# A change to a kernel

A Trainium2 kernel in raw Bass. Each change is traced through the code before it is run; then its result is given, and at the end why.

## The inputs

From the reference program:

~~~python
D_MODEL = 1024
BATCH = 1
SEQ = 256
DEPTH = 1
DEC_BATCH = 1
DEC_SEQ = 64
PAST_LEN = 256
CHUNK = 64
EPS = 1e-6
MLSTM_HEADS = 4
MLSTM_HEAD_DIM = D_MODEL // MLSTM_HEADS
MLSTM_WIDTH = MLSTM_HEADS * MLSTM_HEAD_DIM
CONV_W = 4
GMLP_GROUPS = 4
GMLP_WIDTH = D_MODEL
GMLP_GROUP_DIM = GMLP_WIDTH // GMLP_GROUPS
GMLP_CHUNK = 128
N_MEM = 256
MEM_HEADS = 4
MEM_HEAD_DIM = D_MODEL // MEM_HEADS
MEM_WIDTH = MEM_HEADS * MEM_HEAD_DIM
N_BRANCH = 3
N_GROUPS = 4
EXPERTS_PER_GROUP = 8
N_EXPERTS = N_GROUPS * EXPERTS_PER_GROUP
TOP_K = 2
D_EXPERT = 256
IN_COLS = 4 * MLSTM_WIDTH + 2 * MLSTM_HEADS + 2 * GMLP_WIDTH + MEM_WIDTH + N_BRANCH * D_MODEL
kernel_name = "hybrid_mlstm_gmlp_memattn_hmoe_step"
~~~

The reference program's inputs, by name, type and shape:

~~~text
x_prompt: float32 [1, 256, 1024]
x_sample: float32 [1, 64, 1024]
mem_prompt: float32 [1, 256, 1024]
cache_mem_k: float32 [1, 1, 256, 4, 256]
cache_mem_v: float32 [1, 1, 256, 4, 256]
state_mlstm_C: float32 [1, 1, 4, 256, 256]
state_mlstm_n: float32 [1, 1, 4, 256]
state_mlstm_m: float32 [1, 1, 4]
state_mlstm_conv: float32 [1, 1, 3, 2048]
norm_mix_g: float32 [1, 1024]
w_in: float32 [1, 1024, 10248]
mlstm_i_b: float32 [1, 4]
mlstm_f_b: float32 [1, 4]
mlstm_conv_w: float32 [1, 4, 2048]
mlstm_conv_b: float32 [1, 2048]
mlstm_norm_g: float32 [1, 1024]
gmlp_norm_g: float32 [1, 1024]
gmlp_norm_b: float32 [1, 1024]
gmlp_w_s: float32 [1, 4, 128, 128]
gmlp_b_s: float32 [1, 4, 128]
mem_norm_g: float32 [1, 1024]
w_mem_k: float32 [1, 1024, 1024]
w_mem_v: float32 [1, 1024, 1024]
w_br_mlstm: float32 [1, 1024, 1024]
w_br_gmlp: float32 [1, 1024, 1024]
w_br_mem: float32 [1, 1024, 1024]
w_out: float32 [1, 1024, 1024]
norm_moe_g: float32 [1, 1024]
w_router_group: float32 [1, 1024, 4]
b_router_group: float32 [1, 4]
w_router_expert: float32 [1, 1024, 32]
b_router_expert: float32 [1, 32]
w_exp_gate: float32 [1, 32, 1024, 256]
w_exp_up: float32 [1, 32, 1024, 256]
w_exp_down: float32 [1, 32, 256, 1024]
norm_final_g: float32 [1024]
~~~

## The kernel

This version passes the check below. Parts that the changes do not touch are left out, as marked.

~~~python
import numpy as np
from contextlib import ExitStack
import concourse.bass as bass
from concourse import mybir
FP32 = mybir.dt.float32
FP32R = mybir.dt.float32r
I32 = mybir.dt.int32
U32 = mybir.dt.uint32
ALU = mybir.AluOpType
ACT = mybir.ActivationFunctionType
AX = mybir.AxisListType
D = 1024
KC = D // 128
TP, TS = 256, 64
T = TP + TS
TILES = [(0, 128), (128, 128), (256, 64)]
H, HD = 4, 256
CW = 4
NMEM = 256
G, EPG, DE = 4, 8, 256
E = G * EPG
EPS = 1e-6
QSCALE = HD ** -0.5
RING = 2
UW = 2048
RAWW = (CW - 1) + TP + (CW - 1) + TS
SRAW = CW - 1 + TP
CONVW = RAWW - (CW - 1)
WTW = TP + 128 + TS
SLOTS = 128
LEVELS = -(-T // SLOTS)
NS = 6
STREAM = []
# ... lines 34 to 38 left out
NU = len(STREAM)
AT = {what: u for u, what in enumerate(STREAM)}
NQ = 2 * KC
QK0, V0, O0, I0, F0, U0, GV0, MQ0, GATE0 = 0, 2048, 3072, 4096, 4100, 4104, 5128, 6152, 7176
P_MIX, P_MEM, P_MOE, P_HN, P_CW, P_CB, P_ALL = 0, 8, 16, 24, 32, 96, 112
def make_steps():
    units, steps = [], []
    def step(kind, *args, ring="ms", eng="D", **kw):
        steps.append(dict(kind=kind, args=args, ring=ring, eng=eng, **kw))
    def unit(*what):
        units.append(what)
        return len(units) - 1
# ... lines 51 to 103 left out
    def event():
        if events:
            f, h = events.pop(0)
            f(h)
# ... lines 108 to 112 left out
    def branch_out(b, w, ev=lambda: None):
        for u in range(4):
            ng = unit("w_in", GATE0 + b * D + u * 256)
            nb = unit(w, u * 256)
            for c in (2 * u, 2 * u + 1):
                step("gate", b, c, ring="pj", eng="A", unit=ng, last=c % 2 == 1)
            for c in (2 * u, 2 * u + 1):
                step("br", b, c, ring="pj", eng="D", unit=nb, last=c % 2 == 1)
                ev()
# ... lines 122 to 150 left out
STEPS, UNITS = make_steps()
NBANK = {"pj": 4, "ms": 4}
# ... lines 153 to 163 left out
def build_kernel(nc, ins, outs):
    I, O = ins, outs
    ctx = ExitStack()
    with ctx:
        def sb(name, shape, dt=FP32):
            return ctx.enter_context(nc.sbuf_tensor(name, shape, dt))
        def sem(name):
            return ctx.enter_context(nc.semaphore(name))
        place = [0]
        ARENA = 48544
        ARENA_AT = 229344 - 4 * ARENA
        arena = nc.alloc_sbuf_tensor_at("arena", [128, ARENA], FP32, offset=ARENA_AT, align_bytes=32)
        def rounded(name, off, *dims):
            return nc.alloc_sbuf_tensor_at(name, [128, *dims], FP32R, offset=ARENA_AT + 4 * off, align_bytes=32)
        def at(off, *dims):
            n = int(np.prod(dims))
            assert off + n <= ARENA, (off, n)
            v = arena[:, off:off + n]
            if len(dims) == 2:
                v = v.rearrange("p (a b) -> p a b", b=dims[1])
            elif len(dims) == 3:
                v = v.rearrange("p (a b c) -> p a b c", b=dims[1], c=dims[2])
            elif len(dims) == 4:
                v = v.rearrange("p (a b c d) -> p a b c d", b=dims[1], c=dims[2], d=dims[3])
            return v
        def region(n):
            place[0] += n
            return place[0] - n
# ... lines 192 to 194 left out
        XS = region(3 * D)
        xs_tm = at(XS, 3, D)
        h_tm = at(XS, 3, D)
        R_IG, R_F, R_AB, R_EX, R_LF, R_BC, R_A, R_M, R_MM = range(9)
# ... lines 199 to 204 left out
        ringw = at(RING0, RING, UW)
        SP0 = region(2 * 2 * UW)
        unit_r = [rounded(f"unit_r{k}", SP0 + k * 2 * UW, 2, UW) for k in range(2)]
# ... lines 208 to 217 left out
        def take(*dims):
            v = at(off[0], *dims)
            off[0] += int(np.prod(dims))
            return v
# ... lines 222 to 225 left out
        gv_tm = at(Q0, 3, D)
# ... lines 227 to 245 left out
        uT = oT
# ... lines 247 to 255 left out
        SLOT_AT = (XN0, BR0, Q0, Q0 + 2 * UW, RING0, SP0)
# ... lines 257 to 291 left out
        before = sb("before", [128, 128])
        onesr = sb("onesr", [4, TP])
        ones128 = sb("ones128", [128, 128])
        prT = sb("prT", [128, P_ALL])
        stT = sb("stT", [128, 56])
        ib = sb("ib", [H, 1])
        fb = sb("fb", [H, 1])
        m0c = sb("m0c", [H, 1])
        wr = sb("wr", [128, KC, G + E])
        wrb = sb("wrb", [G + E, 1])
        wif = sb("wif", [128, KC, 2 * H])
        bs = sb("bs", [1, H * 128])
        ws2 = sb("ws2", [128, 2 * H, 128])
        ws, wsT = ws2[:, 0:H, :], ws2[:, H:2 * H, :]
        nf_g = ws2[:, :, :].rearrange("p a b -> p (a b)")
        cols = sb("cols", [128, 3, 3, H])
        wbc = sb("wbc", [128, H, TS + 1])
        cvo = sb("cvo", [128, 2, (CW - 1) * 16])
        cvs = sb("cvs", [(CW - 1) * 16, 2, 128])
        ssx = sb("ssx", [128, 24])
        var = sb("var", [128, 24])
# ... lines 313 to 327 left out
        pj = ctx.enter_context(nc.psum_tensor("pj", [128, 4, 512], FP32))
        ms = ctx.enter_context(nc.psum_tensor("ms", [128, 4, 512], FP32))
        BANKS = {"pj": pj, "ms": ms}
        s_x, s_mem, s_par, s_par2, s_par3, s_ws = sem("x_loaded"), sem("mem_loaded"), sem("gate_params_loaded"), sem("rows_loaded"), sem("late_params_loaded"), sem("ws_loaded")
# ... lines 332 to 337 left out
        ready = {"pj": sem("pj_ready"), "ms": sem("ms_ready")}
        freed = {(r, e): sem(f"{r}_evacuated_{e}") for r in ("pj", "ms") for e in "AD"}
# ... lines 340 to 350 left out
        s_c0n, s_vones = sem("n0_placed"), sem("v_ones")
        s_st, s_hsq = sem("sT_ready"), sem("h_squared")
        s_c1out, s_s1out = sem("C1_prompt_out"), sem("C1_sample_out")
        s_c1s = sem("C1_sample_ready")
        s_hn = sem("h_scaled")
        s_mix, s_wsT = sem("gate_used"), sem("wsT_masked")
        s_gng, s_gnd, s_gvout = sem("gn_loaded"), sem("gv_normed"), sem("gv_out")
        s_nfg, s_gm = sem("nf_g_loaded"), sem("moe_g_loaded")
        s_lgx, s_lge, s_route, s_pone = sem("router_arg"), sem("router_exp"), sem("routed"), sem("expert_weights_split")
        s_hnh, s_hnl = sem("hn_high"), sem("hn_rest")
        u_hi, u_lo = sem("unit_high_part"), {"D": sem("unit_rest_first_half"), "P": sem("unit_rest_second_half")}
        s_xnh, s_xnl, s_mnh, s_mnl = sem("xn_high"), sem("xn_rest"), sem("mn_high"), sem("mn_rest")
        s_avh, s_hTh, s_hTl = sem("attention_high"), sem("heads_high"), sem("heads_rest")
        s_uh, s_ul, s_mixh, s_mixl = sem("u_high"), sem("u_rest"), sem("mixture_high"), sem("mixture_rest")
        m_full = [sem(f"expert_unit_full{i}") for i in range(NS)]
        m_hi, m_lo, m_used = sem("unit_high"), sem("unit_rest"), sem("unit_used")
        m_onehot, m_gather, m_xg = sem("token_onehots"), sem("gathered"), sem("x_copied")
# ... lines 368 to 376 left out
        NPJ, NMS = len(_ring_steps["pj"]), len(_ring_steps["ms"])
        def done(*name):
            s = _by_name[name]
            return freed[s["ring"], s["eng"]], s["evacuated"]
        def until(engine, semaphore, value):
            if not isinstance(value, int) or value > 0:
                engine.wait_ge(semaphore, value)
        def loaded(lv, u):
            return m_full[u % NS], 32 * (u // NS + 1) + 32 * (NU // NS) * lv
        def bank_of(s):
            return BANKS[s["ring"]][:, s["at"] % 4, :]
        @block.sync
        def _(sp):
# ... lines 390 to 396 left out
            sp.dma_start(prows[P_CW:P_CW + 64, :], I["mlstm_conv_w"][0].rearrange("j (c p) -> (j c) p", p=128)).then_inc(s_par2, 16)
            sp.dma_start(prows[P_CB:P_CB + 16, :], I["mlstm_conv_b"][0, :].rearrange("(c p) -> c p", p=128)).then_inc(s_par2, 16)
            sp.dma_start(srows[0:48, :], I["state_mlstm_conv"][0, 0].rearrange("j (c p) -> (j c) p", p=128)).then_inc(s_par2, 16)
            sp.dma_start(srows[48:56, :], I["state_mlstm_n"][0, 0].rearrange("h (c p) -> (h c) p", p=128)).then_inc(s_par2, 16)
            for n, (name, col) in enumerate(UNITS):
                if n >= RING:
                    for e in "DP":
                        sp.wait_ge(u_lo[e], n - RING + 1)
                src = I[name][0, :, col:col + 256].rearrange("(k p) n -> p k n", p=128)
                sp.dma_start(ringw[:, n % RING, :].rearrange("p (k n) -> p k n", n=256), src).then_inc(unit_full[n % RING], 16)
            def load_unit(lv, u):
                x, part = STREAM[u]
                if isinstance(lv, int) and u < NS:
                    if u == 0:
                        sp.wait_ge(*done("gate", 1, 7))
                    elif u == 1:
                        sp.wait_ge(*done("br", 0, 7))
                    elif u == 2:
                        sp.wait_ge(*done("br", 1, 7))
                        sp.wait_ge(s_gvout, 16)
                    elif u == 4:
                        for e in "DP":
                            sp.wait_ge(u_lo[e], len(UNITS))
                else:
                    sp.wait_ge(m_used, NU * lv + u - NS + 1)
                if u == NS - 1:
                    sp.wait_ge(m_gather, NQ * (lv + 1))
                dst = raw_w[u % NS]
                if part == "D":
                    for k in range(2):
                        sp.dma_start(dst[:, k * D:(k + 1) * D], I["w_exp_down"][0, x, k * 128:(k + 1) * 128, :]).then_inc(m_full[u % NS], 16)
                else:
                    k0 = 0 if part == "A" else 4
                    for j, name in enumerate(("w_exp_gate", "w_exp_up")):
                        src = I[name][0, x].rearrange("(p k) n -> p k n", k=KC)[:, k0:k0 + 4, :]
                        sp.dma_start(dst[:, j * D:(j + 1) * D].rearrange("p (k n) -> p k n", n=DE), src).then_inc(m_full[u % NS], 16)
# ... lines 433 to 446 left out
        def _(pe):
            mm, tr = nc.tensor.matmul, nc.tensor.transpose
            def project(s, out_rows, out_cols, pairs):
                for k, (l, r) in enumerate(pairs):
                    last = mm(bank_of(s)[0:out_rows, 0:out_cols], l, r, start=k == 0, stop=k == len(pairs) - 1)
                return last
            PARTS = ((0, 0), (0, 1), (1, 0))
            def project_parts(s, out_rows, out_cols, pairs):
                return project(s, out_rows, out_cols, [pairs(k, p, q) for k in range(KC) for p, q in PARTS])
            for s in STEPS:
# ... lines 457 to 459 left out
                if s["at"] >= 4:
                    prev = _ring_steps[s["ring"]][s["at"] - 4]
                    pe.wait_ge(freed[s["ring"], prev["eng"]], prev["evacuated"])
                b = bank_of(s)
                if s["ring"] == "pj":
                    n = s["unit"]
                    for e in "DP":
                        pe.wait_ge(u_lo[e], n + 1)
                    w = unit_r[n % RING][:, :, :].rearrange("p a (k n) -> p a k n", n=256)
                if kind in ("mq", "qk", "o", "u", "gate", "br"):
                    c = a[-1]
                    src = xn_r
                    if kind == "mq":
                        pe.wait_ge(s_xnl, 3)
# ... lines 474 to 609 left out
                    pe.wait_ge(s_hn, 4 * i + 4)
                    for j in range(4):
                        last = tr(b[:, j * 128:j * 128 + n], h_tm[0:n, i, (4 * half + j) * 128:(4 * half + j + 1) * 128], ident[0:n, 0:n])
                elif kind == "sp":
                    c, = a
                    g = c // 2
                    pe.wait_ge(s_par3, 16 * 5)
                    pe.wait_ge(s_gnd, 3)
                    pe.wait_ge(s_wsT, 1)
                    for i, (t0, n) in enumerate(TILES):
                        mm(b[:, t0:t0 + n], gv_tm[0:n, i, c * 128:c * 128 + 128], wsT[0:n, g, 0:n], start=True, stop=False)
                        last = mm(b[:, t0:t0 + n], ones128[0:1, :], bs[0:1, g * 128:g * 128 + n], start=False, stop=True)
                elif kind == "hnT":
                    i, half = a
                    n = TILES[i][1]
                    pe.wait_ge(s_xs, 5 + i + 1)
                    for j in range(4):
                        last = tr(b[:, j * 128:j * 128 + n], xs_tm[0:n, i, (4 * half + j) * 128:(4 * half + j + 1) * 128], ident[0:n, 0:n])
                elif kind == "router":
                    pe.wait_ge(*done("hnT", 2, 0))
                    pe.wait_ge(*done("hnT", 2, 1))
                    pe.wait_ge(s_par3, 16 * 5)
                    last = project(s, G + E, T, [(wr[:, k, :], hnT[:, k, :]) for k in range(KC)])
                elif kind == "lgt":
                    pe.wait_ge(*done("router"))
                    for i, (t0, n) in enumerate(TILES):
                        last = tr(b[0:n, i * (G + E):(i + 1) * (G + E)], lgT[0:G + E, t0:t0 + n], ident[0:G + E, 0:G + E])
                elif kind == "ranks":
# ... lines 638 to 646 left out
            def gather(lv):
                until(pe, m_add, 6 * G * lv)
                until(pe, m_yl, 2 * G * lv)
                pe.wait_ge(m_onehot, 3 * lv + 3)
                pe.wait_ge(s_hnl, 3 * lv + 3)
                for q in range(NQ):
                    c, part = q // 2, q % 2
                    if q >= 4:
                        pe.wait_ge(m_xg, NQ * lv + q - 3)
                    for i in range(3):
                        last = mm(gather_banks[q % 4], hn_r[:, part, i, c, :], og[:, i, :, :].rearrange("p g s -> p (g s)"), start=i == 0, stop=i == 2)
                    last.then_inc(m_gather, 1)
            def slot_weights(lv):
                pe.wait_ge(s_pone, 1)
                until(pe, m_htl, E * lv)
                for g in range(G):
                    for part in range(2):
                        for i in range(3):
                            last = mm(ms[:, 0, g * EPG:(g + 1) * EPG], og[:, i, g, :], pone_r[:, part, i, g * EPG:(g + 1) * EPG],
                                      start=g + part + i == 0, stop=part + i == 3, skip_group_check=True)
                last.then_inc(m_comb, 1)
            def onehots_T(lv, g):
                if g >= 2:
                    pe.wait_ge(m_ohT, G * lv + g - 1)
                for i in range(3):
                    last = tr(ms[:, 2 + g % 2, i * 128:(i + 1) * 128], og_f[:, i, g, :], ident[:, :])
                last.then_inc(m_tr, 1)
# ... lines 674 to 689 left out
            def hidden_T(lv, x):
                pe.wait_ge(m_hid, E * lv + x + 1)
                until(pe, m_htl, E * lv + x - 1)
                if x < 2:
                    pe.wait_ge(m_combined, lv + 1)
                for c in range(2):
                    last = tr(ms[:, x % 2, c * 128:c * 128 + 128], hid[:, x % 2, c * 128:c * 128 + 128], ident[:, :])
                last.then_inc(m_ht, 1)
            def down(lv, x):
                u, e = AT[x, "D"], x % EPG
                pe.wait_ge(m_lo, NU * lv + u + 1)
                pe.wait_ge(m_htl, E * lv + x + 1)
                if e == 0:
                    until(pe, m_yl, 2 * (G * lv + x // EPG))
                for half in range(2):
                    for c in range(2):
                        for m, (xp, wp) in enumerate(PARTS):
                            last = mm(pj[:, 2 + half, :], hidT[:, x % 2, xp, c, :], w_r[u % NS][:, wp, c * D + half * 512:c * D + half * 512 + 512],
                                      start=e == 0 and c + m == 0, stop=e == EPG - 1 and c == 1 and m == 2)
                last.then_inc(m_used, 1)
            def scatter(lv, g, o):
                i, half = o // 2, o % 2
                gg = G * lv + g
                if o == 0:
                    pe.wait_ge(m_yl, 2 * gg + 2)
                    pe.wait_ge(m_ohT, G * (lv + 1))
                    until(pe, m_add, 6 * gg)
                elif o >= 2:
                    pe.wait_ge(m_add, 6 * gg + o - 1)
                for part in range(2):
                    last = mm(ms[:, 2 + half, :], ohT[:, g, i * 128:(i + 1) * 128], yo[:, part, half * 512:half * 512 + 512], start=part == 0, stop=part == 1)
                last.then_inc(m_scatter, 1)
# ... lines 722 to 749 left out
        def _(act):
            af = nc.scalar.activation
            chained = [0]
            def link(ins):
                chained[0] += 1
                ins.then_inc(achain, 1)
                act.wait_ge(achain, chained[0])
# ... lines 757 to 762 left out
            act.wait_ge(s_x, 48)
            for i, (t0, n) in enumerate(TILES):
                af(xs_tm[0:n, i, :], x_tm[0:n, i, :], ACT.Square, accum_out=ssx[0:n, i:i + 1]).then_inc(s_ss, 1)
            act.wait_ge(s_mem, 32)
            for i in range(2):
                af(mnT[:, 4 * i:4 * i + 4, :].rearrange("p a b -> p (a b)"), mem_tm[:, i, :], ACT.Square, accum_out=ssx[:, 3 + i:4 + i]).then_inc(s_ss, 1)
            act.dma_start(bs[:, :], I["gmlp_b_s"][0].rearrange("(a g) t -> a (g t)", a=1)).then_inc(s_par3, 16)
            act.dma_start(ws[:, :, :], I["gmlp_w_s"][0].rearrange("g t s -> t g s")).then_inc(s_ws, 16)
            act.dma_start(wr[:, :, 0:G], I["w_router_group"][0].rearrange("(k p) n -> p k n", p=128)).then_inc(s_par3, 16)
            act.dma_start(wr[:, :, G:G + E], I["w_router_expert"][0].rearrange("(k p) n -> p k n", p=128)).then_inc(s_par3, 16)
            act.dma_start(wrb[0:G, :], I["b_router_group"][0, :].rearrange("(h a) -> h a", a=1)).then_inc(s_par3, 16)
            act.dma_start(wrb[G:G + E, :], I["b_router_expert"][0, :].rearrange("(h a) -> h a", a=1)).then_inc(s_par3, 16)
            act.wait_ge(s_var, 1)
            af(sd[:, 0:5], var[:, 0:5], ACT.Sqrt).then_inc(s_sd, 1)
            def unit_first_part(n):
                act.wait_ge(unit_full[n % RING], 16 * (n // RING + 1))
                if n >= RING:
                    act.wait_ge(ready["pj"], _last_use[n - RING] + 1)
                af(unit_r[n % RING][:, 0, :], ringw[:, n % RING, :], ACT.Copy).then_inc(u_hi, 1)
            unit_first_part(0)
            unit_first_part(1)
            def unit_high(lv, u):
                act.wait_ge(*loaded(lv, u))
                af(w_r[u % NS][:, 0, :], raw_w[u % NS], ACT.Copy).then_inc(m_hi, 1)
            def hn_high(i):
                n = TILES[i][1]
                af(hn_r[0:n, 0, i, :, :], xs_tm[0:n, i, :].rearrange("t (p k) -> t k p", k=KC), ACT.Copy).then_inc(s_hnh, 1)
            def silu(c):
                act.wait_ge(s_conv, c + 1)
                af(qkT[:, c, 0:TP], cvb[:, c % 2, 0:TP], ACT.Silu)
                af(qkT[:, c, TP:T], cvb[:, c % 2, SRAW:SRAW + TS], ACT.Silu).then_inc(s_silu, 1)
            for s in STEPS:
                kind, a = s["kind"], s["args"]
# ... lines 796 to 881 left out
                elif kind == "heads_done":
# ... lines 883 to 885 left out
                    act.wait_ge(*done("c1", 3, 1, 1))
                    act.dma_start(gn_g, I["gmlp_norm_g"][0, :].partition_broadcast(128)).then_inc(s_gng, 16)
                    act.dma_start(gn_b, I["gmlp_norm_b"][0, :].partition_broadcast(128)).then_inc(s_gng, 16)
                elif kind == "gv":
                    u, i = a
                    n = TILES[i][1]
                    af(gv_tm[0:n, i, u * 256:u * 256 + 256], b[0:n, 0:256], ACT.Gelu_apprx_tanh).then_inc(free, 1)
                elif kind == "hT" and a[1] == 1:
                    i = a[0]
                    t0, n = TILES[i]
                    act.wait_ge(*done("hT", i, 1))
                    if i == 0:
                        act.wait_ge(*done("br", 2, 7))
                    af(br_r[:, 0, :, t0:t0 + n], oT[:, :, t0:t0 + n], ACT.Copy).then_inc(s_hTh, 1)
                elif kind == "sp":
                    c, = a
                    act.wait_ge(*done("sp", c))
                    if c == 0:
                        act.wait_ge(s_c1out, 32 * H)
                        act.wait_ge(s_s1out, 32 * H)
                    af(u_r[:, 0, c, :], uT[:, c, :], ACT.Copy).then_inc(s_uh, 1)
                elif kind == "br" and a[0] == 1:
                    c = a[1]
                    act.wait_ge(s_mix, 16 + c + 1)
                    af(mix_r[:, 0, c, :], mixT[:, c, :], ACT.Copy).then_inc(s_mixh, 1)
                elif kind == "u":
                    if a[0] == 0:
                        act.wait_ge(s_hTl, 3)
                    af(uT[:, a[0], :], b[:, 0:T], ACT.Gelu_apprx_tanh).then_inc(free, 1)
                    if a[0] == 1:
                        act.wait_ge(s_var, 3)
                        af(sd[:, 17:20], var[:, 17:20], ACT.Sqrt).then_inc(s_sd, 1)
                elif kind == "res" and a == (0, 0):
                    act.wait_ge(*done("br", 1, 7))
                    act.dma_start(gm_g, I["norm_moe_g"][0, :].partition_broadcast(128)).then_inc(s_gm, 16)
                    act.dma_start(nf_g, I["norm_final_g"].partition_broadcast(128)).then_inc(s_nfg, 16)
                    act.wait_ge(s_gvout, 16)
                elif kind == "res" and a == (1, 0):
                    unit_high(0, 0)
                    unit_high(0, 1)
                elif kind == "res" and a[0] == 3:
                    i = a[1]
                    n = TILES[i][1]
                    if i == 0:
                        act.wait_ge(*done("hT", 2, 1))
                        af(sd[:, 23:24], var[:, 23:24], ACT.Sqrt)
                    act.wait_ge(*done("res", 3, i))
# ... lines 933 to 951 left out
            def x_copy(lv, q):
                act.wait_ge(m_gather, NQ * lv + q + 1)
                af(xg[:, q // 2, q % 2, :], gather_banks[q % 4], ACT.Copy).then_inc(m_xg, 1)
            def silu_gate(lv, x):
                act.wait_ge(m_used, NU * lv + AT[x, "B"] + 1)
                until(act, m_hid, E * lv + x - 1)
                af(sgh[:, x % 2, :], pj[:, x % 2, 0:DE], ACT.Silu).then_inc(m_silu, 1)
            def hidden_high(lv, x):
                act.wait_ge(m_ht, E * lv + x + 1)
                if x >= 2:
                    act.wait_ge(m_used, NU * lv + AT[x - 2, "D"] + 1)
                af(hidT[:, x % 2, 0, :, :].rearrange("p a b -> p (a b)"), ms[:, x % 2, 0:DE], ACT.Copy).then_inc(m_hth, 1)
            def onehots_T(lv, g):
                act.wait_ge(m_tr, G * lv + g + 1)
                af(ohT[:, g, :], ms[:, 2 + g % 2, 0:384], ACT.Copy).then_inc(m_ohT, 1)
            def y_high(lv, g):
                act.wait_ge(m_used, NU * lv + AT[EPG * g + EPG - 1, "D"] + 1)
                until(act, m_scatter, 6 * (G * lv + g))
                for half in range(2):
                    af(yo[:, 0, half * 512:half * 512 + 512], pj[:, 2 + half, :], ACT.Copy).then_inc(m_yh, 1)
# ... lines 972 to 1009 left out
        def _(dve):
            v = nc.vector
            chained = [0]
            def link(ins):
                chained[0] += 1
                ins.then_inc(dchain, 1)
                dve.wait_ge(dchain, chained[0])
            def refine(k, c0, c1):
                dve.wait_ge(s_sd, k)
                link(v.reciprocal(rs[:, c0:c1], sd[:, c0:c1]))
                link(v.tensor_tensor(nt[:, c0:c1], rs[:, c0:c1], rs[:, c0:c1], ALU.mult))
                link(v.tensor_tensor(nt[:, c0:c1], nt[:, c0:c1], var[:, c0:c1], ALU.mult))
                link(v.tensor_scalar(nt[:, c0:c1], nt[:, c0:c1], -0.5, 1.5, ALU.mult, ALU.add))
                link(v.tensor_tensor(rs[:, c0:c1], rs[:, c0:c1], nt[:, c0:c1], ALU.mult))
# ... lines 1024 to 1035 left out
            def token_onehots():
                for i in range(3):
                    v.tensor_tensor(og[:, i, :, :], slotno[:, :].unsqueeze(1).to_broadcast([128, G, SLOTS]),
                                    key[:, i, :].unsqueeze(2).to_broadcast([128, G, SLOTS]), ALU.is_equal).then_inc(m_onehot, 1)
            def hn_rest(lv, i):
                n = TILES[i][1]
                dve.wait_ge(s_hnh, 3 * lv + i + 1)
                v.tensor_tensor(hn_r[0:n, 1, i, :, :], xs_tm[0:n, i, :].rearrange("t (p k) -> t k p", k=KC), hn_r[0:n, 0, i, :, :], ALU.subtract).then_inc(s_hnl, 1)
            def unit_second_part(n):
                dve.wait_ge(u_hi, n + 1)
                v.tensor_tensor(unit_r[n % RING][:, 1, 0:UW // 2], ringw[:, n % RING, 0:UW // 2], unit_r[n % RING][:, 0, 0:UW // 2], ALU.subtract).then_inc(u_lo["D"], 1)
            def rest(dst, x, high, count, value, signal):
                dve.wait_ge(count, value)
                v.tensor_tensor(dst, x, high, ALU.subtract).then_inc(signal, 1)
            def unit_rest(lv, u):
                dve.wait_ge(m_hi, NU * lv + u + 1)
                v.tensor_tensor(w_r[u % NS][:, 1, :], raw_w[u % NS], w_r[u % NS][:, 0, :], ALU.subtract).then_inc(m_lo, 1)
            def heads_rest(i):
                t0, n = TILES[i]
                rest(br_r[:, 1, :, t0:t0 + n], oT[:, :, t0:t0 + n], br_r[:, 0, :, t0:t0 + n], s_hTh, i + 1, s_hTl)
            for s in STEPS:
# ... lines 1057 to 1079 left out
                elif kind == "gi":
                    dve.wait_ge(s_par, 16 * 4)
                    v.tensor_scalar(rows[0:H, R_IG, :], b[0:H, 0:T], ib[:, 0:1], None, ALU.add).then_inc(free, 1)
                elif kind == "gf":
                    v.tensor_scalar(rows[0:H, R_F, :], b[0:H, 0:T], fb[:, 0:1], None, ALU.add).then_inc(free, 1)
                    dve.wait_ge(*done("gf"))
                    v.scalar_tensor_tensor(rows[0:H, R_AB, :], rows[0:H, R_F, :], -1.0, rows[0:H, R_F, :], ALU.mult, ALU.max).then_inc(s_g1, 1)
# ... lines 1087 to 1184 left out
                elif kind == "c1" and a[1] == 1:
# ... lines 1186 to 1188 left out
                    if dk == 0:
                        dve.wait_ge(s_c0[h % 2], 16 * (h // 2 + 1))
                        dve.wait_ge(s_c0n, max(h, 1))
                    v.scalar_tensor_tensor(c1s[:, dk, 0:HD + 1], C0[:, h % 2, dk, 0:HD + 1], wbc[:, h, TS:TS + 1], b[:, 0:HD + 1], ALU.mult, ALU.add).then_inc(free, 1)
                    if dk == 1 and h < 2:
                        dve.wait_ge(*done("c1", h, 1, 1))
                        v.tensor_copy(C0[:, h, :, HD:HD + 1], stT[:, 52 + 2 * h:54 + 2 * h].unsqueeze(2)).then_inc(s_c0n, 1)
                elif kind == "heads_done":
                    dve.wait_ge(s_hsq, 12)
                    v.tensor_scalar(var[:, 5:17], ssx[:, 5:17], 1.0 / HD, EPS, ALU.mult, ALU.add).then_inc(s_var, 1)
                    refine(2, 5, 17)
                    for i, (t0, n) in enumerate(TILES):
# ... lines 1201 to 1211 left out
                        c = 4 * half + j
                        ins = v.scalar_tensor_tensor(oT[:, c, t0:t0 + n], b[:, j * 128:j * 128 + n], prT[:, P_HN + c:P_HN + c + 1], oT[:, c, t0:t0 + n], ALU.mult, ALU.mult)
                    ins.then_inc(free, 1)
                elif kind == "gv_norm":
                    heads_rest(2)
                    dve.wait_ge(*done("gv", 3, 2))
                    for i, (t0, n) in enumerate(TILES):
                        for q in range(2):
                            ins = v.bn_stats(bst[0:n, i, 6 * q:6 * q + 6], gv_tm[0:n, i, 512 * q:512 * q + 512])
                        link(ins)
                        link(v.bn_aggr(bag[0:n, i, :], bst[0:n, i, :]))
                        ins = v.tensor_scalar(var[0:n, 17 + i:18 + i], bag[0:n, i, 1:2], EPS, None, ALU.add)
                    ins.then_inc(s_var, 1)
                elif kind == "u" and a[0] in (3, 5, 7):
# ... lines 1226 to 1228 left out
                    for i, (t0, n) in list(enumerate(TILES))[a[0] // 2 - 1:a[0] // 2]:
                        link(v.tensor_scalar(gv_tm[0:n, i, :], gv_tm[0:n, i, :], bag[0:n, i, 0:1], rs[0:n, 17 + i:18 + i], ALU.subtract, ALU.mult))
                        link(v.tensor_tensor(gv_tm[0:n, i, :], gv_tm[0:n, i, :], gn_g[0:n, :], ALU.mult))
                        v.tensor_tensor(gv_tm[0:n, i, :], gv_tm[0:n, i, :], gn_b[0:n, :], ALU.add).then_inc(s_gnd, 1)
                elif kind == "sp":
                    c, = a
                    dve.wait_ge(*done("u", c))
                    v.tensor_tensor(uT[:, c, :], uT[:, c, :], b[:, 0:T], ALU.mult).then_inc(free, 1)
                    for j in range(max(c - 1, 0), c if c < 7 else 8):
                        rest(u_r[:, 1, j, :], uT[:, j, :], u_r[:, 0, j, :], s_uh, j + 1, s_ul)
                elif kind == "br":
                    br, c = a
                    dve.wait_ge(*done("gate", br, c))
                    k = 8 * (2, 0, 1).index(br) + c
# ... lines 1243 to 1246 left out
                    else:
                        v.tensor_tensor(sg[:, k % 2, :], b[:, 0:T], sg[:, k % 2, :], ALU.mult).then_inc(free, 1)
                        dve.wait_ge(*done("br", br, c))
                        v.tensor_tensor(mixT[:, c, :], mixT[:, c, :], sg[:, k % 2, :], ALU.add).then_inc(s_mix, 1)
                        if br == 1:
                            for j in range(max(c - 1, 0), c if c < 7 else 8):
                                rest(mix_r[:, 1, j, :], mixT[:, j, :], mix_r[:, 0, j, :], s_mixh, j + 1, s_mixl)
                elif kind == "res":
                    u, i = a
                    n = TILES[i][1]
                    v.tensor_tensor(x_tm[0:n, i, u * 256:u * 256 + 256], x_tm[0:n, i, u * 256:u * 256 + 256], b[0:n, 0:256], ALU.add).then_inc(free, 1)
                    if (u, i) == (1, 0):
                        unit_rest(0, 0)
                        unit_rest(0, 1)
                    if u == 3:
                        dve.wait_ge(s_ss, 6 + i)
                        c = 20 + i
                        v.tensor_scalar(var[:, c:c + 1], ssx[:, c:c + 1], 1.0 / D, EPS, ALU.mult, ALU.add).then_inc(s_var, 1)
                        refine(4 + i, c, c + 1)
                        if i == 0:
# ... lines 1267 to 1272 left out
                elif kind == "router":
                    v.memset(hn_r[64:128, :, 2, :, :].bitcast(FP32), 0.0)
                    v.memset(lg, 0.0)
                    v.memset(group8, -3.0e38)
                    for i in range(3):
                        hn_rest(0, i)
                    dve.wait_ge(s_par3, 16 * 5)
                    dve.wait_ge(ready["ms"], s["at"] + 1)
                    v.tensor_scalar(lgT[0:G + E, :], bank_of(s)[0:G + E, 0:T], wrb[:, 0:1], None, ALU.add).then_inc(freed["ms", "D"], 1)
                elif kind == "lgt":
                    v.tensor_copy(lg[:, 0:2, :].rearrange("p a b -> p (a b)"), b[:, 0:2 * (G + E)])
                    v.tensor_copy(lg[0:64, 2, :], b[0:64, 2 * (G + E):3 * (G + E)]).then_inc(free, 1)
                    dve.wait_ge(*done("lgt"))
# ... lines 1286 to 1293 left out
                    dve.wait_ge(s_const, 2)
                    v.tensor_tensor(ohg, iog[:, :, :], gid.to_broadcast([128, 3, G]), ALU.is_equal).then_inc(s_route, 1)
                    v.tensor_tensor(expo[:, :, 0:G], lg[:, :, 0:G], gmax[:, :, 0:1].to_broadcast([128, 3, G]), ALU.subtract)
                    dve.wait_ge(s_route, 1)
# ... lines 1298 to 1303 left out
                    link(ins)
                    v.tensor_tensor(expo[:, :, G:G + 1], emax[:, :, 1:2], emax[:, :, 0:1], ALU.subtract).then_inc(s_lgx, 1)
                elif kind == "ranks":
                    link(v.scalar_tensor_tensor(key, b[:, 0:3 * G].rearrange("p (i g) -> p i g", g=G), 1.0, ohg, ALU.add, ALU.mult))
# ... lines 1308 to 1336 left out
            def hidden(lv, x):
                dve.wait_ge(m_silu, E * lv + x + 1)
                until(dve, m_ht, E * lv + x - 1)
                v.scalar_tensor_tensor(hid[:, x % 2, :], pj[:, x % 2, DE:2 * DE], comb[:, x:x + 1], sgh[:, x % 2, :], ALU.mult, ALU.mult).then_inc(m_hid, 1)
            def hidden_rest(lv, x):
                dve.wait_ge(m_hth, E * lv + x + 1)
                v.tensor_tensor(hidT[:, x % 2, 1, :, :].rearrange("p a b -> p (a b)"), ms[:, x % 2, 0:DE], hidT[:, x % 2, 0, :, :].rearrange("p a b -> p (a b)"),
                                ALU.subtract).then_inc(m_htl, 1)
            def y_rest(lv, g):
                for half in range(2):
                    dve.wait_ge(m_yh, 2 * (G * lv + g) + half + 1)
                    cols_ = slice(half * 512, half * 512 + 512)
                    v.tensor_tensor(yo[:, 1, cols_], pj[:, 2 + half, :], yo[:, 0, cols_], ALU.subtract).then_inc(m_yl, 1)
            def add_result(lv, g, o):
                i, half = o // 2, o % 2
                n = TILES[i][1]
                dve.wait_ge(m_scatter, 6 * (G * lv + g) + o + 1)
                x_ = x_tm[0:n, i, half * 512:half * 512 + 512]
                v.tensor_tensor(x_, x_, ms[0:n, 2 + half, :], ALU.add).then_inc(m_add, 1)
# ... lines 1356 to 1383 left out
            with dve.Fori(1, LEVELS) as lv:
                with dve.If(need >= lv):
                    dve.wait_ge(m_scatter, 6 * G * lv)
                    v.tensor_scalar(key, key, -float(SLOTS), None, ALU.add).then_inc(t_key, 1)
                    v.memset(hn_r[64:128, :, 2, :, :].bitcast(FP32), 0.0)
                    dve.wait_ge(t_key, lv)
# ... lines 1390 to 1395 left out
            dve.wait_ge(s_ss, 11)
            v.tensor_scalar(var[:, 0:3], ssx[:, 0:3], 1.0 / D, EPS, ALU.mult, ALU.add).then_inc(s_var, 1)
            refine(7, 0, 3)
            dve.wait_ge(s_nfg, 16)
# ... lines 1400 to 1402 left out
        def _(pool):
            g = nc.gpsimd
            pchain = ctx.enter_context(nc.semaphore("pool_chain"))
            chained = [0]
            def link(ins):
                chained[0] += 1
                ins.then_inc(pchain, 1)
                pool.wait_ge(pchain, chained[0])
# ... lines 1411 to 1420 left out
            g.affine_select(out=sel[0:H, :, :], in_=sel[0:H, :, :], compare_op=ALU.not_equal, fill=1.0, base=0, pattern=[[-1, H], [0, 128]], channel_multiplier=1).then_inc(s_const, 1)
            pool.wait_ge(s_const, 2)
            def load_cache_k(h):
                pool.dma_start(cmk[:, h % 2, :, :], I["cache_mem_k"][0, 0, :, h, :].rearrange("(j p) d -> p j d", p=128)).then_inc(s_cachek[h % 2], 16)
            def load_cache_v(h):
                pool.dma_start(cmv[:, h % 2, :, :], I["cache_mem_v"][0, 0, :, h, :].rearrange("(j p) d -> p j d", p=128)).then_inc(s_cachev[h % 2], 16)
            def unit_second_part(n):
                pool.wait_ge(u_hi, n + 1)
                g.tensor_tensor(unit_r[n % RING][:, 1, UW // 2:], ringw[:, n % RING, UW // 2:], unit_r[n % RING][:, 0, UW // 2:], ALU.subtract).then_inc(u_lo["P"], 1)
            def load_state(h):
                pool.dma_start(C0[:, h % 2, :, 0:HD], I["state_mlstm_C"][0, 0, h].rearrange("(k p) e -> p k e", p=128)).then_inc(s_c0[h % 2], 16)
            for h in range(2):
                load_cache_k(h)
                load_cache_v(h)
            unit_second_part(0)
            unit_second_part(1)
            for s in STEPS:
                kind, a = s["kind"], s["args"]
                if kind == "bc":
                    h, = a
                    pool.wait_ge(s_wexp, h + 1)
                    for c0, n in ((0, 128), (256, 128), (384, 64)):
                        g.affine_select(out=wt[0:n, h, c0:c0 + n], in_=wt[0:n, h, c0:c0 + n], compare_op=ALU.is_ge, fill=0.0, base=0,
                                        pattern=[[1, n]], channel_multiplier=-1).then_inc(s_wt, 1)
                elif kind == "wsT":
                    pool.wait_ge(*done("wsT"))
                    g.affine_select(out=wsT[:, :, :], in_=wsT[:, :, :], compare_op=ALU.is_ge, fill=0.0, base=0,
                                    pattern=[[0, H], [1, 128]], channel_multiplier=-1).then_inc(s_wsT, 1)
                elif kind == "cols":
                    pool.wait_ge(s_g3, 1)
                    pool.dma_start(O["mlstm_m_prompt"][0, 0, :].rearrange("(h a) -> h a", a=1), rows[0:H, R_MM, TP - 1:TP]).then_inc(s_mout, 16)
                    pool.dma_start(O["mlstm_m_sample"][0, 0, :].rearrange("(h a) -> h a", a=1), rows[0:H, R_MM, T - 1:T]).then_inc(s_mout, 16)
                elif kind == "paramsync":
# ... lines 1454 to 1477 left out
                elif kind == "c1" and a[2] == 1:
# ... lines 1479 to 1481 left out
                    pool.dma_start(C[0, 0, h].rearrange("(k p) e -> p k e", p=128), src[:, :, 0:HD]).then_inc(out, 16)
                    pool.dma_start(n[0, 0, h].rearrange("(k p a) -> p k a", p=128, a=1), src[:, :, HD:HD + 1], allow_slow_non_contiguous=True).then_inc(out, 16)
                    if seq == 1 and h < 2:
                        load_state(h + 2)
                elif kind == "u" and a[0] == 7:
                    pool.wait_ge(s_gnd, 3)
                    pool.dma_start(O["gmlp_v_sample"][0, 0], gv_tm[0:64, 2, :]).then_inc(s_gvout, 16)
                if s["ring"] == "pj" and s["last"] and s["unit"] + RING < len(UNITS):
                    unit_second_part(s["unit"] + RING)
            pool.wait_ge(s_nfg, 16)
            pool.wait_ge(s_mout, 32)
            pool.wait_ge(s_memout, 64)
            pool.wait_ge(s_cvout, 32)
            pool.wait_ge(s_c1out, 32 * H)
            pool.wait_ge(s_s1out, 32 * H)
            pool.wait_ge(s_gvout, 16)
INS = ["x_prompt", "x_sample", "mem_prompt", "cache_mem_k", "cache_mem_v", "state_mlstm_C", "state_mlstm_n", "state_mlstm_m", "state_mlstm_conv",
# ... lines 1499 to 1501 left out
OUTS = [("y_prompt", (1, TP, D)), ("y_sample", (1, TS, D)), ("mem_k_prompt", (1, 1, NMEM, H, HD)), ("mem_v_prompt", (1, 1, NMEM, H, HD)),
# ... lines 1503 to 1505 left out
def kernel(**inputs):
# ... lines 1507 to 1510 left out
    for name in INS:
        a = np.ascontiguousarray(inputs[name])
        arrays["in_" + name] = a
        ins[name] = nc.dram_tensor("in_" + name, a.shape, mybir.dt.from_np(a.dtype), kind="ExternalInput").ap()
    for name, shape in OUTS:
        outs[name] = nc.dram_tensor("out_" + name, shape, FP32, kind="ExternalOutput").ap()
# ... lines 1517 to 1520 left out
~~~

## The check

Each version is built for the chip and then run in the instruction-level simulator with its race detector on. The run must end, and the outputs must be finite and agree with the reference within bounds. A version can fail by a data race, a semaphore race, a deadlock, NaN or inf, wrong values, a read of memory that it has not written, or a refusal by the build. The simulator fills memory that was never written with NaN and refuses most reads of bytes that still belong to an earlier tile.

## Change 1, to the kernel above

~~~diff
--- before.py
+++ after.py
@@ -300,7 +300,8 @@
         wr = sb("wr", [128, KC, G + E])
         wrb = sb("wrb", [G + E, 1])
         wif = sb("wif", [128, KC, 2 * H])
-        bs = sb("bs", [1, H * 128])
+        bsT = sb("bsT", [128, H, T])
+        spb = sb("spb", [128, T])
         ws2 = sb("ws2", [128, 2 * H, 128])
         ws, wsT = ws2[:, 0:H, :], ws2[:, H:2 * H, :]
         nf_g = ws2[:, :, :].rearrange("p a b -> p (a b)")
@@ -354,11 +355,12 @@
         s_c1s = sem("C1_sample_ready")
         s_hn = sem("h_scaled")
         s_mix, s_wsT = sem("gate_used"), sem("wsT_masked")
+        s_bs, s_spm = sem("spatial_bias_loaded"), sem("u_gated")
         s_gng, s_gnd, s_gvout = sem("gn_loaded"), sem("gv_normed"), sem("gv_out")
         s_nfg, s_gm = sem("nf_g_loaded"), sem("moe_g_loaded")
         s_lgx, s_lge, s_route, s_pone = sem("router_arg"), sem("router_exp"), sem("routed"), sem("expert_weights_split")
         s_hnh, s_hnl = sem("hn_high"), sem("hn_rest")
-        u_hi, u_lo = sem("unit_high_part"), {"D": sem("unit_rest_first_half"), "P": sem("unit_rest_second_half")}
+        u_hi, u_lo = sem("dense_unit_high"), sem("dense_unit_rest")
         s_xnh, s_xnl, s_mnh, s_mnl = sem("xn_high"), sem("xn_rest"), sem("mn_high"), sem("mn_rest")
         s_avh, s_hTh, s_hTl = sem("attention_high"), sem("heads_high"), sem("heads_rest")
         s_uh, s_ul, s_mixh, s_mixl = sem("u_high"), sem("u_rest"), sem("mixture_high"), sem("mixture_rest")
@@ -400,8 +402,7 @@
             sp.dma_start(srows[48:56, :], I["state_mlstm_n"][0, 0].rearrange("h (c p) -> (h c) p", p=128)).then_inc(s_par2, 16)
             for n, (name, col) in enumerate(UNITS):
                 if n >= RING:
-                    for e in "DP":
-                        sp.wait_ge(u_lo[e], n - RING + 1)
+                    sp.wait_ge(u_lo, n - RING + 1)
                 src = I[name][0, :, col:col + 256].rearrange("(k p) n -> p k n", p=128)
                 sp.dma_start(ringw[:, n % RING, :].rearrange("p (k n) -> p k n", n=256), src).then_inc(unit_full[n % RING], 16)
             def load_unit(lv, u):
@@ -415,8 +416,7 @@
                         sp.wait_ge(*done("br", 1, 7))
                         sp.wait_ge(s_gvout, 16)
                     elif u == 4:
-                        for e in "DP":
-                            sp.wait_ge(u_lo[e], len(UNITS))
+                        sp.wait_ge(u_lo, len(UNITS))
                 else:
                     sp.wait_ge(m_used, NU * lv + u - NS + 1)
                 if u == NS - 1:
@@ -463,8 +463,7 @@
                 b = bank_of(s)
                 if s["ring"] == "pj":
                     n = s["unit"]
-                    for e in "DP":
-                        pe.wait_ge(u_lo[e], n + 1)
+                    pe.wait_ge(u_lo, n + 1)
                     w = unit_r[n % RING][:, :, :].rearrange("p a (k n) -> p a k n", n=256)
                 if kind in ("mq", "qk", "o", "u", "gate", "br"):
                     c = a[-1]
@@ -613,12 +612,10 @@
                 elif kind == "sp":
                     c, = a
                     g = c // 2
-                    pe.wait_ge(s_par3, 16 * 5)
                     pe.wait_ge(s_gnd, 3)
                     pe.wait_ge(s_wsT, 1)
                     for i, (t0, n) in enumerate(TILES):
-                        mm(b[:, t0:t0 + n], gv_tm[0:n, i, c * 128:c * 128 + 128], wsT[0:n, g, 0:n], start=True, stop=False)
-                        last = mm(b[:, t0:t0 + n], ones128[0:1, :], bs[0:1, g * 128:g * 128 + n], start=False, stop=True)
+                        last = mm(b[:, t0:t0 + n], gv_tm[:, i, c * 128:c * 128 + 128], wsT[:, g, 0:n], start=True, stop=True)
                 elif kind == "hnT":
                     i, half = a
                     n = TILES[i][1]
@@ -628,7 +625,7 @@
                 elif kind == "router":
                     pe.wait_ge(*done("hnT", 2, 0))
                     pe.wait_ge(*done("hnT", 2, 1))
-                    pe.wait_ge(s_par3, 16 * 5)
+                    pe.wait_ge(s_par3, 16 * 4)
                     last = project(s, G + E, T, [(wr[:, k, :], hnT[:, k, :]) for k in range(KC)])
                 elif kind == "lgt":
                     pe.wait_ge(*done("router"))
@@ -766,7 +763,8 @@
             act.wait_ge(s_mem, 32)
             for i in range(2):
                 af(mnT[:, 4 * i:4 * i + 4, :].rearrange("p a b -> p (a b)"), mem_tm[:, i, :], ACT.Square, accum_out=ssx[:, 3 + i:4 + i]).then_inc(s_ss, 1)
-            act.dma_start(bs[:, :], I["gmlp_b_s"][0].rearrange("(a g) t -> a (g t)", a=1)).then_inc(s_par3, 16)
+            for t0, n in TILES:
+                act.dma_start(bsT[:, :, t0:t0 + n], I["gmlp_b_s"][0][:, 0:n].partition_broadcast(128)).then_inc(s_bs, 16)
             act.dma_start(ws[:, :, :], I["gmlp_w_s"][0].rearrange("g t s -> t g s")).then_inc(s_ws, 16)
             act.dma_start(wr[:, :, 0:G], I["w_router_group"][0].rearrange("(k p) n -> p k n", p=128)).then_inc(s_par3, 16)
             act.dma_start(wr[:, :, G:G + E], I["w_router_expert"][0].rearrange("(k p) n -> p k n", p=128)).then_inc(s_par3, 16)
@@ -899,7 +897,7 @@
                     af(br_r[:, 0, :, t0:t0 + n], oT[:, :, t0:t0 + n], ACT.Copy).then_inc(s_hTh, 1)
                 elif kind == "sp":
                     c, = a
-                    act.wait_ge(*done("sp", c))
+                    act.wait_ge(s_spm, c + 1)
                     if c == 0:
                         act.wait_ge(s_c1out, 32 * H)
                         act.wait_ge(s_s1out, 32 * H)
@@ -1043,7 +1041,7 @@
                 v.tensor_tensor(hn_r[0:n, 1, i, :, :], xs_tm[0:n, i, :].rearrange("t (p k) -> t k p", k=KC), hn_r[0:n, 0, i, :, :], ALU.subtract).then_inc(s_hnl, 1)
             def unit_second_part(n):
                 dve.wait_ge(u_hi, n + 1)
-                v.tensor_tensor(unit_r[n % RING][:, 1, 0:UW // 2], ringw[:, n % RING, 0:UW // 2], unit_r[n % RING][:, 0, 0:UW // 2], ALU.subtract).then_inc(u_lo["D"], 1)
+                v.tensor_tensor(unit_r[n % RING][:, 1, :], ringw[:, n % RING, :], unit_r[n % RING][:, 0, :], ALU.subtract).then_inc(u_lo, 1)
             def rest(dst, x, high, count, value, signal):
                 dve.wait_ge(count, value)
                 v.tensor_tensor(dst, x, high, ALU.subtract).then_inc(signal, 1)
@@ -1215,6 +1213,7 @@
                 elif kind == "gv_norm":
                     heads_rest(2)
                     dve.wait_ge(*done("gv", 3, 2))
+                    v.memset(gv_tm[64:128, 2, :], 0.0)
                     for i, (t0, n) in enumerate(TILES):
                         for q in range(2):
                             ins = v.bn_stats(bst[0:n, i, 6 * q:6 * q + 6], gv_tm[0:n, i, 512 * q:512 * q + 512])
@@ -1233,7 +1232,13 @@
                 elif kind == "sp":
                     c, = a
                     dve.wait_ge(*done("u", c))
-                    v.tensor_tensor(uT[:, c, :], uT[:, c, :], b[:, 0:T], ALU.mult).then_inc(free, 1)
+                    if c == 0:
+                        dve.wait_ge(s_bs, 48)
+                    else:
+                        dve.wait_ge(s_spm, c)
+                    v.tensor_tensor(spb[:, :], b[:, 0:T], bsT[:, c // 2, :], ALU.add).then_inc(free, 1)
+                    dve.wait_ge(*done("sp", c))
+                    v.tensor_tensor(uT[:, c, :], uT[:, c, :], spb[:, :], ALU.mult).then_inc(s_spm, 1)
                     for j in range(max(c - 1, 0), c if c < 7 else 8):
                         rest(u_r[:, 1, j, :], uT[:, j, :], u_r[:, 0, j, :], s_uh, j + 1, s_ul)
                 elif kind == "br":
@@ -1276,7 +1281,7 @@
                     v.memset(group8, -3.0e38)
                     for i in range(3):
                         hn_rest(0, i)
-                    dve.wait_ge(s_par3, 16 * 5)
+                    dve.wait_ge(s_par3, 16 * 4)
                     dve.wait_ge(ready["ms"], s["at"] + 1)
                     v.tensor_scalar(lgT[0:G + E, :], bank_of(s)[0:G + E, 0:T], wrb[:, 0:1], None, ALU.add).then_inc(freed["ms", "D"], 1)
                 elif kind == "lgt":
@@ -1424,16 +1429,11 @@
                 pool.dma_start(cmk[:, h % 2, :, :], I["cache_mem_k"][0, 0, :, h, :].rearrange("(j p) d -> p j d", p=128)).then_inc(s_cachek[h % 2], 16)
             def load_cache_v(h):
                 pool.dma_start(cmv[:, h % 2, :, :], I["cache_mem_v"][0, 0, :, h, :].rearrange("(j p) d -> p j d", p=128)).then_inc(s_cachev[h % 2], 16)
-            def unit_second_part(n):
-                pool.wait_ge(u_hi, n + 1)
-                g.tensor_tensor(unit_r[n % RING][:, 1, UW // 2:], ringw[:, n % RING, UW // 2:], unit_r[n % RING][:, 0, UW // 2:], ALU.subtract).then_inc(u_lo["P"], 1)
             def load_state(h):
                 pool.dma_start(C0[:, h % 2, :, 0:HD], I["state_mlstm_C"][0, 0, h].rearrange("(k p) e -> p k e", p=128)).then_inc(s_c0[h % 2], 16)
             for h in range(2):
                 load_cache_k(h)
                 load_cache_v(h)
-            unit_second_part(0)
-            unit_second_part(1)
             for s in STEPS:
                 kind, a = s["kind"], s["args"]
                 if kind == "bc":
@@ -1486,8 +1486,6 @@
                 elif kind == "u" and a[0] == 7:
                     pool.wait_ge(s_gnd, 3)
                     pool.dma_start(O["gmlp_v_sample"][0, 0], gv_tm[0:64, 2, :]).then_inc(s_gvout, 16)
-                if s["ring"] == "pj" and s["last"] and s["unit"] + RING < len(UNITS):
-                    unit_second_part(s["unit"] + RING)
             pool.wait_ge(s_nfg, 16)
             pool.wait_ge(s_mout, 32)
             pool.wait_ge(s_memout, 64)
~~~

### Trace

1. Hunks in order.
- `bs` is replaced by `bsT` [128, 4, 320] and `spb` [128, 320].
- New semaphores `s_bs`, `s_spm`; `u_lo` becomes one semaphore.
- SP: two waits on the single `u_lo`.
- PE: `u_lo` wait. "sp" drops the `s_par3` wait and the bias matmul, and contracts over all 128 partitions with `start=True, stop=True`.
- PE and DVE "router": `s_par3` target 80 becomes 64.
- ACT: three broadcast DMAs into `bsT` on `s_bs`; "sp" waits on `s_spm`.
- DVE: `unit_second_part` covers the full `UW`; new `memset(gv_tm[64:128, 2, :])`; "sp" becomes an add into `spb` and a multiply.
- Pool: `unit_second_part` and its calls are removed.

2. SBUF space. The arena starts at 229344 − 4·48544 = 35168 bytes, and the `sb` tensors have to lie outside it. Above it only 229376 − 229344 = 32 bytes remain, so they lie below. The Trainium skill, page "SBUF — State Buffer", gives 16 KiB of descriptor scratch. If that sits at the bottom, 18784 bytes are left.
- Growth: `bsT` 5120 + `spb` 1280 − `bs` 2048 = +4352 bytes.
- Printed tensors: `before` 512, `onesr` 1024, `ones128` 512, `prT` 448, `stT` 224, `ib`, `fb`, `m0c` 12, `wr` 1152, `wrb` 4, `wif` 256, `ws2` 4096, `cols` 144, `wbc` 1040, `cvo` 384, `cvs` 1024, `ssx` 96, `var` 96.
- These sum to 11024. With `bs` the old printed total is 13072; with the new tensors it is 15376.
- That leaves 3408 bytes for the omitted allocations (lines 257–291, 313–327) plus alignment. Names such as `ident`, `slotno`, `iog` and `bst` are allocated there, some possibly in the arena.
- `ARENA` was not reduced. The total cannot be formed from the printed lines, so an overflow is possible and unproven.

3. `u_lo`. DVE increments it once per unit, after `dve.wait_ge(u_hi, n + 1)`.
- SP n = 2 waits for 1, meaning unit 0 has been read in full from slot 0. PE unit n waits for n + 1. u = 4 waits for `len(UNITS)`.
- The old "D" semaphore had these same targets, so DVE already calls the function once per unit.
- Who frees `unit_r[n % 2][:, 1, :]` from PE's reads of unit n − 2? ACT waits `ready["pj"] >= _last_use[n - RING] + 1` before it increments `u_hi`, which orders both halves.
- No printed line still indexes `u_lo[...]`.

4. Waits that left with Pool. `u_hi >= n + 1` disappears at every unit. What remains on Pool has its own printed waits: `s_wexp`, `done("wsT")`, `s_g3`, `s_gnd >= 3`. `load_state(h + 2)` rewrites `C0[:, h % 2, :, 0:HD]` in the "c1", dk = 1 step, and the wait in front of it is in omitted lines 1479–1481. The initial cache loads precede the removed calls, so their order is unchanged.

5. `s_par3`. Four DMAs remain (two `wr`, two `wrb`), so 64 is the full count and both router waits match. PE "sp" no longer reads anything loaded on it. `s_bs` gets three DMAs, and 48 is its full count, waited at c = 0. The three destinations are columns 0:128, 128:256, 256:320, covering all of T without overlap. The shapes are [128, 4, n] on both sides, fp32 to fp32, so the ACT queue needs no cast.

6. DVE "sp".
- c = 0: waits `done("u", 0)` and `s_bs >= 48`; the add reads one PSUM input and one SBUF input and increments `free`; then `done("sp", 0)`; the multiply takes `s_spm` to 1.
- c = 1: `s_spm >= 1` protects the rewrite of `spb`; `rest` for j = 0 waits `s_uh >= 1`, which ACT gives after `s_spm >= 1`.
- c = 7: waits `s_spm >= 7`, multiplies to 8, then j = 6, 7 need `s_uh` 7 and 8; ACT's c = 7 needs `s_spm >= 8`, already issued.
- One `free` increment per step is kept, so bank reuse is unchanged. There is no cycle and each semaphore has a single incrementer.

7. PE "sp" PSUM flags. Three matmuls write columns 0:128, 128:256, 256:320 of one bank, each `start=True`. The Trainium skill, page "PSUM — Partial Sum Buffer", says the start flag clears written-bits and leaves data, so earlier columns survive when nothing accumulates afterwards.

8. Values for tile 2. The contraction now includes partitions 64..127. `wsT[64:128, g, 0:64]` is masked by `pattern=[[0, H], [1, 128]]`, `channel_multiplier=-1`, `is_ge`: column − partition is negative there, so the fill is 0.0. The select covers `wsT[:, :, :]`. `gv_tm[64:128, 2, :]` is zero by the memset, so the added terms are 0·0. The bias `b_s[g, 0:n]` per tile equals the old `bs[g*128 : g*128+n]`, with g = c // 2.

9. Is the memset ordered before PE's read? It has no increment of its own. It is followed by `bn_stats` for i = 0 with `link(ins)`, and later by the `s_gnd` increments; PE waits `s_gnd >= 3`. The Trainium skill, page "PSUM — Partial Sum Buffer", states that the VectorE queue is strict FIFO and engine-attached increments fire on completion. Many linked DVE instructions lie between the memset and the third `s_gnd` increment, so that wait closes the read.

10. Is the memset ordered after earlier users of those bytes? `gv_tm = at(Q0, 3, D)` aliases the `Q0` region, whose earlier tenants are defined in omitted lines. The memset touches columns Q0 + 2048..3071 on partitions 64..127, bytes the "gv" steps do not write. It follows `dve.wait_ge(*done("gv", 3, 2))`, the last ACT write over the same columns on partitions 0..63. Those ACT writes had to follow every earlier access spanning those columns, and a 128-partition tenant's accesses cover both halves. An access confined to partitions 64..127 is not visible in the printed code.

11. Later tenants of `Q0` (`SLOT_AT[2]`). `load_unit` u = 2 waits `done("br", 1, 7)` and `s_gvout`. Branch 1 consumes `u_r`, which comes after every "sp" step, so PE's widened reads have finished by then. The `gmlp_v_sample` store reads partitions 0:64 only.

12. Weighing. No printed line gives a race, a stuck wait or a wrong value. The riskiest new access is PE's read of `gv_tm[64:128, 2, :]`, closed by the memset and `pe.wait_ge(s_gnd, 3)`. The largest open risk is the 4352-byte growth below a fixed arena, which would show as a build refusal, but the printed allocations do not establish it. A smaller risk is a dropped Pool ordering in omitted lines. The forecast is a pass.

Verdict before the run: it passes the check (chance of passing: 62 in 100).

### Result

The version failed with a data race.

~~~text
RaceCondition: Single-core race (core 0)
WRITE(var) without proper synchronization with prior op WRITE(arena_49) that updates x_loaded to 16, but this WRITE only waited on x_loaded >= 0. The prior op is SDMA packets on HWDGE queue of SP (qSPDynamicHW) engines 0,1,2,3,4,5,6,7,8,9,10,11,12,13,14,15 (#0 on engine 0).
Prior Instruction I-73 :  SP DMACopy out=[dt.float32@arena_49_set:[[48544, 128], [1, 1024]]] in=[dt.float32@in_x_prompt_set:[[1024, 128], [1, 1024]]] queue=qSPDynamicHW mode=Copy oob_is_err=True cce_op=AluOpType.bypass single_packet=False ant_dge_precooked=True  update:S[x_loaded]+=16
Current Instruction I-10956 : DVE Memset out=[dt.float32@var_set:[[24, 128], [1, 24]]] mode=Const constant=1065353216 
~~~

## Trying a fix

Step 2 named the space fault as possible and unproven: the 4352 bytes of growth from `bsT` and `spb` push `var` across 35168 into `arena`, where DMA I-73 (`x_loaded` to 16) writes while Memset I-10956 waits for 0. Storing the 2048-byte bias once and adding in PSUM removes all growth.

~~~diff
--- before.py
+++ after.py
@@ -301,6 +301,5 @@
         wrb = sb("wrb", [G + E, 1])
         wif = sb("wif", [128, KC, 2 * H])
-        bsT = sb("bsT", [128, H, T])
-        spb = sb("spb", [128, T])
+        bsT = sb("bsT", [128, H, 128])
         ws2 = sb("ws2", [128, 2 * H, 128])
         ws, wsT = ws2[:, 0:H, :], ws2[:, H:2 * H, :]
@@ -764,6 +763,5 @@
             for i in range(2):
                 af(mnT[:, 4 * i:4 * i + 4, :].rearrange("p a b -> p (a b)"), mem_tm[:, i, :], ACT.Square, accum_out=ssx[:, 3 + i:4 + i]).then_inc(s_ss, 1)
-            for t0, n in TILES:
-                act.dma_start(bsT[:, :, t0:t0 + n], I["gmlp_b_s"][0][:, 0:n].partition_broadcast(128)).then_inc(s_bs, 16)
+            act.dma_start(bsT[:, :, :], I["gmlp_b_s"][0].partition_broadcast(128)).then_inc(s_bs, 16)
             act.dma_start(ws[:, :, :], I["gmlp_w_s"][0].rearrange("g t s -> t g s")).then_inc(s_ws, 16)
             act.dma_start(wr[:, :, 0:G], I["w_router_group"][0].rearrange("(k p) n -> p k n", p=128)).then_inc(s_par3, 16)
@@ -898,5 +896,5 @@
                 elif kind == "sp":
                     c, = a
-                    act.wait_ge(s_spm, c + 1)
+                    act.wait_ge(*done("sp", c))
                     if c == 0:
                         act.wait_ge(s_c1out, 32 * H)
@@ -1234,10 +1232,10 @@
                     dve.wait_ge(*done("u", c))
                     if c == 0:
-                        dve.wait_ge(s_bs, 48)
-                    else:
-                        dve.wait_ge(s_spm, c)
-                    v.tensor_tensor(spb[:, :], b[:, 0:T], bsT[:, c // 2, :], ALU.add).then_inc(free, 1)
-                    dve.wait_ge(*done("sp", c))
-                    v.tensor_tensor(uT[:, c, :], uT[:, c, :], spb[:, :], ALU.mult).then_inc(s_spm, 1)
+                        dve.wait_ge(s_bs, 16)
+                    for t0, n in TILES:
+                        ins = v.tensor_tensor(b[:, t0:t0 + n], b[:, t0:t0 + n], bsT[:, c // 2, 0:n], ALU.add)
+                    ins.then_inc(s_spm, 1)
+                    dve.wait_ge(s_spm, c + 1)
+                    v.tensor_tensor(uT[:, c, :], uT[:, c, :], b[:, 0:T], ALU.mult).then_inc(free, 1)
                     for j in range(max(c - 1, 0), c if c < 7 else 8):
                         rest(u_r[:, 1, j, :], uT[:, j, :], u_r[:, 0, j, :], s_uh, j + 1, s_ul)
~~~

`bsT` takes 4·128·4 = 2048 bytes, exactly what `bs` took, and `spb` is gone, so the allocations return below the arena. The three adds end in one `s_spm` increment, awaited before the multiply; `free` now follows the multiply, so PE and ACT both see finished work. The new risks are the in-place PSUM write and a fault the overlap hid, such as the `gv_tm` memset or a lost Pool wait. The forecast is a pass. Chance of passing: 80 in 100.

The patched version passed the check.

The pass confirms that removing the growth removes the reported overlap; the patched version was not run on a chip. Step 2 did not find the fault, as the text before the patch says: it called an overflow possible and unproven, and the run showed it. The patch cures the fault: `bsT` is back at 2048 bytes and no wait hides shared bytes. It gives up `spb` and the early `free`, so a bank is released only after the multiply. No run tested the in-place PSUM add or the restored `done("sp", c)` wait alone. How much room is left below the arena stays unknown.

## Why change 1 failed

The deciding rule comes from the message: the build accepted the layout, and two differently named tensors are reported as conflicting writes, so they share bytes. The DMA loads the input `x_prompt` into the arena, likely near its start, and the memset fills a tensor that should lie below it. The change adds neither instruction; in the passing kernel disjoint addresses protected them, and no semaphore was needed.

A chip would be harmed too (not run): the small tensor and the loaded input would overwrite each other, and a wait would only order that.

The trace in hindsight. Step 2 reached the right place and miscounted: "with the new tensors it is 15376". It added the net growth of 4352 to 11024, a sum that already excluded `bs`. The total is 13072 + 4352 = 17424, so under the step's own assumption about the scratch the margin is 1360 bytes, not 3408. The printed use of `sel`, `pattern=[[-1, H], [0, 128]]`, implies 2048 bytes, above that margin if `sel` is an `sb` tensor; its allocation is not printed.

Step 12 said the growth "would show as a build refusal". That assumed `nc.sbuf_tensor` respects a range placed by `alloc_sbuf_tensor_at`. The printed `rounded` tensors are placed over the arena's own bytes, so that call tolerates overlap, and aliasing was the outcome to test.

The second risk named, "a dropped Pool ordering", was not reported; the patched version keeps the Pool removal and passes in the simulator.

To carry over. When a change enlarges automatically placed SBUF tensors beside an arena pinned at a fixed offset, add their bytes from the new list of tensors, with padding, to the address where their placement starts, and compare the end with that offset. An overrun can build cleanly and appear as two differently named tensors sharing bytes.
